# Down projection, hand-over between the two column halves: weight look-ahead, ordering of weight low parts, and the time of the last first-half combinations

A Trainium2 kernel in Tile, reviewed for correctness before it was run.

## The reference

~~~python
import jax, jax.numpy as jnp
from jax import lax
import numpy as np
D_MODEL = 1024
BATCH = 1
SEQ = 512
DEPTH = 1
CHUNK = 128
RET_HEADS = 4
RET_DK = 128
RET_DV = 256
RET_QK_W = RET_HEADS * RET_DK
RET_V_W = RET_HEADS * RET_DV
SGU_GROUPS = 4
SGU_W = 1024
SGU_GW = SGU_W // SGU_GROUPS
D_FF = 2816
CONV_W = 3
ROPE_BASE = 10000.0
EPS = 1e-6
IN_SPLITS = (RET_QK_W, RET_QK_W, RET_V_W, RET_V_W, SGU_W, SGU_W, D_MODEL, D_MODEL)
IN_W = sum(IN_SPLITS)
kernel_name = "hybrid_retention_sgu_convffn_block"
def _rmsnorm(x, g):
    xf = x.astype(jnp.float32)
    y = xf * lax.rsqrt(jnp.mean(xf * xf, axis=-1, keepdims=True) + EPS)
    return (y * g.astype(jnp.float32)).astype(x.dtype)
def _layernorm(x, g=None, b=None):
    xf = x.astype(jnp.float32)
    mu = jnp.mean(xf, axis=-1, keepdims=True)
    var = jnp.mean(jnp.square(xf - mu), axis=-1, keepdims=True)
    y = (xf - mu) * lax.rsqrt(var + EPS)
    if g is not None:
        y = y * g.astype(jnp.float32) + b.astype(jnp.float32)
    return y.astype(x.dtype)
def _rotary(t):
    S, d = t.shape[1], t.shape[-1]
    half = d // 2
    inv_freq = 1.0 / (ROPE_BASE ** (jnp.arange(half, dtype=jnp.float32) / half))
    ang = jnp.arange(S, dtype=jnp.float32)[:, None] * inv_freq[None, :]
    cos = jnp.cos(ang)[None, :, None, :].astype(t.dtype)
    sin = jnp.sin(ang)[None, :, None, :].astype(t.dtype)
    t1, t2 = t[..., :half], t[..., half:]
    return jnp.concatenate([t1 * cos - t2 * sin, t1 * sin + t2 * cos], axis=-1)
def _to_chunks(t):
    B, S, H, d = t.shape
    return t.reshape(B, S // CHUNK, CHUNK, H, d).transpose(0, 3, 1, 2, 4)
def _from_chunks(t):
    B, H, N, C, d = t.shape
    return t.transpose(0, 2, 3, 1, 4).reshape(B, N * C, H, d)
def _retention_one_direction(q, k, v, log_gamma, strict):
    dt = q.dtype
    idx = jnp.arange(CHUNK, dtype=jnp.float32)
    diff = idx[:, None] - idx[None, :]
    mask = (diff > 0) if strict else (diff >= 0)
    lg = log_gamma[:, None, None]
    dmat = jnp.where(mask[None], jnp.exp(jnp.where(mask, diff, 0.0)[None] * lg), 0.0)
    s = jnp.einsum('bhncd,bhnmd->bhncm', q, k) * dmat[None, :, None].astype(dt)
    intra = jnp.einsum('bhncm,bhnme->bhnce', s, v)
    zeta = jnp.exp((CHUNK - 1.0 - idx)[None, :] * log_gamma[:, None]).astype(dt)
    xi = jnp.exp((idx + 1.0)[None, :] * log_gamma[:, None]).astype(dt)
    decay_c = jnp.exp(CHUNK * log_gamma).astype(dt)[None, :, None, None]
    kv = jnp.einsum('bhnmd,bhnme->nbhde', k, v * zeta[None, :, None, :, None])
    def step(state, kv_n):
        return decay_c * state + kv_n, state
    _, r_prev = lax.scan(step, jnp.zeros_like(kv[0]), kv)
    cross = jnp.einsum('bhncd,nbhde->bhnce', q * xi[None, :, None, :, None], r_prev)
    return intra + cross
def _retention_branch(q, k, v, g, ret_decay_logit, w_ret_o):
    B, S, _ = q.shape
    q = _rotary(q.reshape(B, S, RET_HEADS, RET_DK))
    k = _rotary(k.reshape(B, S, RET_HEADS, RET_DK)) * (RET_DK ** -0.5)
    v = v.reshape(B, S, RET_HEADS, RET_DV)
    log_gamma = jax.nn.log_sigmoid(ret_decay_logit.astype(jnp.float32))
    fwd = _retention_one_direction(_to_chunks(q), _to_chunks(k), _to_chunks(v), log_gamma[0], False)
    qb, kb, vb = (jnp.flip(t, axis=1) for t in (q, k, v))
    bwd = _retention_one_direction(_to_chunks(qb), _to_chunks(kb), _to_chunks(vb), log_gamma[1], True)
    o = _from_chunks(fwd) + jnp.flip(_from_chunks(bwd), axis=1)
    o = _layernorm(o).reshape(B, S, RET_V_W)
    return (o * jax.nn.silu(g)) @ w_ret_o
def _sgu_branch(u, sv, sgu_ln_g, sgu_ln_b, w_spatial, b_spatial, w_sgu_o):
    B, S, _ = u.shape
    u = jax.nn.gelu(u)
    sv = _layernorm(jax.nn.gelu(sv), sgu_ln_g, sgu_ln_b)
    svc = sv.reshape(B, S // CHUNK, CHUNK, SGU_GROUPS, SGU_GW)
    mixed = jnp.einsum('gpq,bnqgc->bnpgc', w_spatial, svc) + b_spatial.T[None, None, :, :, None]
    y = u * mixed.reshape(B, S, SGU_W)
    return y @ w_sgu_o
def _conv_gated_mlp(h, w_up, conv_w, conv_b, w_down):
    hid = h @ w_up
    c = hid.shape[-1]
    hid = lax.conv_general_dilated(
        hid, conv_w.reshape(CONV_W, 1, c), window_strides=(1,),
        padding=((CONV_W // 2, CONV_W // 2),),
        dimension_numbers=('NWC', 'WIO', 'NWC'), feature_group_count=c) + conv_b
    a, b = jnp.split(hid, 2, axis=-1)
    return (jax.nn.gelu(a) * b) @ w_down
def setup_inputs(seed: int = 0) -> dict:
    key = jax.random.key(seed)
    ks = jax.random.split(key, 20)
    f32 = jnp.float32
    nrm = lambda k, shape, s: jax.random.normal(k, shape, f32) * s
    gamma0 = 1.0 - 2.0 ** (-5.0 - np.arange(RET_HEADS, dtype=np.float32))
    logit0 = jnp.asarray(np.log(gamma0) - np.log1p(-gamma0), f32)
    return {
        "x": nrm(ks[0], (BATCH, SEQ, D_MODEL), 1.0),
        "g_pre_mix": 1.0 + nrm(ks[1], (D_MODEL,), 0.05),
        "w_in": nrm(ks[2], (D_MODEL, IN_W), D_MODEL ** -0.5),
        "ret_decay_logit": logit0[None, :] + nrm(ks[3], (2, RET_HEADS), 0.1),
        "sgu_ln_g": 1.0 + nrm(ks[4], (SGU_W,), 0.05),
        "sgu_ln_b": nrm(ks[5], (SGU_W,), 0.02),
        "w_spatial": nrm(ks[6], (SGU_GROUPS, CHUNK, CHUNK), CHUNK ** -0.5),
        "b_spatial": nrm(ks[7], (SGU_GROUPS, CHUNK), 0.02),
        "w_ret_o": nrm(ks[8], (RET_V_W, D_MODEL), RET_V_W ** -0.5),
        "w_sgu_o": nrm(ks[9], (SGU_W, D_MODEL), SGU_W ** -0.5),
        "w_out": nrm(ks[10], (D_MODEL, D_MODEL), D_MODEL ** -0.5),
        "g_post_mix": 1.0 + nrm(ks[11], (D_MODEL,), 0.05),
        "g_pre_ffn": 1.0 + nrm(ks[12], (D_MODEL,), 0.05),
        "w_up": nrm(ks[13], (D_MODEL, 2 * D_FF), D_MODEL ** -0.5),
        "conv_w": nrm(ks[14], (CONV_W, 2 * D_FF), CONV_W ** -0.5),
        "conv_b": nrm(ks[15], (2 * D_FF,), 0.02),
        "w_down": nrm(ks[16], (D_FF, D_MODEL), D_FF ** -0.5),
        "g_post_ffn": 1.0 + nrm(ks[17], (D_MODEL,), 0.05),
    }
def reference(x, g_pre_mix, w_in, ret_decay_logit, sgu_ln_g, sgu_ln_b, w_spatial, b_spatial,
              w_ret_o, w_sgu_o, w_out, g_post_mix, g_pre_ffn, w_up, conv_w, conv_b, w_down,
              g_post_ffn):
    for _ in range(DEPTH):
        h = _rmsnorm(x, g_pre_mix)
        proj = h @ w_in
        q, k, v, g, u, sv, a_ret, a_sgu = jnp.split(proj, list(np.cumsum(IN_SPLITS)[:-1]), axis=-1)
        y_ret = _retention_branch(q, k, v, g, ret_decay_logit, w_ret_o)
        y_sgu = _sgu_branch(u, sv, sgu_ln_g, sgu_ln_b, w_spatial, b_spatial, w_sgu_o)
        merged = jax.nn.sigmoid(a_ret) * y_ret + jax.nn.sigmoid(a_sgu) * y_sgu
        x = x + _rmsnorm(merged @ w_out, g_post_mix)
        h2 = _rmsnorm(x, g_pre_ffn)
        x = x + _rmsnorm(_conv_gated_mlp(h2, w_up, conv_w, conv_b, w_down), g_post_ffn)
    return x
_drawn_inputs = setup_inputs
def setup_inputs(seed=0):
    import zlib
    import numpy as np
    out = dict(_drawn_inputs(seed))
    spreads = {}
    factors = {'sgu_ln_b': 4.193, 'b_spatial': 4.633, 'conv_b': 3.396}
    for name, (base, spread) in spreads.items():
        noise = np.random.default_rng([zlib.crc32(name.encode()), seed]).standard_normal(out[name].shape)
        drawn = base * np.exp(spread * noise) if base else spread * noise
        out[name] = __import__('jax').numpy.asarray(drawn.astype(out[name].dtype))
    for name, factor in factors.items():
        out[name] = (out[name] * factor).astype(out[name].dtype)
    return out
~~~

## The kernel before

This version passed the check below.

Parts that the change does not touch are left out, as marked.

~~~python
from contextlib import ExitStack
import numpy as np
import concourse.bass as bass
import concourse.tile as tile
from concourse import mybir
from concourse.masks import make_identity
from concourse._compat import with_exitstack
F32 = mybir.dt.float32
F32R = mybir.dt.float32r
AF = mybir.ActivationFunctionType
ALU = mybir.AluOpType
P = 128
D = 1024
S = 512
NT = S // P
KD = D // P
DFF = 2816
NF = DFF // P
H = 4
DK = 128
DV = 256
EPS = 1e-6
NW = 146
U0, GATE0, GATE1 = 32, 40, 72
LOOK = 4
NBLK = 60
WARM = 18
RES_OUT = 6
DOWN0 = NW - NF
DP = 9
WHOLE = NF - 2 * DP
EAGER = 5
WIDE = 7
ADDED = (0, 2)
UP0 = DOWN0 - 2 * NF
EARLY = 4
COUPLES = [(i, i + 1) for i in range(4, 20, 2)]
PRE, LNG, LNB = 0, 8, 16
CW, CB = 24, 24 + 3 * 2 * NF
DEC = CB + 2 * NF
NPAR = DEC + 8
@with_exitstack
def tile_block(ctx: ExitStack, tc, xT, x, wall, par, cs, wsp, bsp, gpost, gpre, gffn, out):
    nc = tc.nc
    sb = ctx.enter_context(tc.tile_pool(name="sb", bufs=1))
    pp = ctx.enter_context(tc.tile_pool(name="pp", bufs=8, space=bass.MemoryType.PSUM))
    dp_ = ctx.enter_context(tc.tile_pool(name="dp", bufs=1, space=bass.MemoryType.DRAM))
    uid = [0]
    def nm(s):
        uid[0] += 1
        return f"{s}_{uid[0]}"
    def blk(dt=F32, n="blk", shape=(P, S)):
        return sb.tile(list(shape), dt, tag="blk", bufs=NBLK, name=nm(n))
    def two(dt=F32R, n="two"):
        return sb.tile([P, 2 * S], dt, tag="two", bufs=8, name=nm(n))
    def tmp(n="tmp", shape=(P, S)):
        return sb.tile(list(shape), F32, tag="tmp", bufs=6, name=nm(n))
    def halves(n):
        return [blk(n=n), blk(n=n)]
    def small(n, w, bufs=2):
        return sb.tile([P, w], F32, tag=n, bufs=bufs, name=nm(n))
    def ps(shape=(P, S)):
        return pp.tile(list(shape), F32, tag="ps", name=nm("ps"))
    def const(n, shape):
        return sb.tile(list(shape), F32, tag=n, bufs=1, name=n)
    def copy(o, i):
        nc.scalar.activation(out=o, in_=i, func=AF.Copy)
    def as32(t):
        return t.bitcast(F32)
    def split(hi, lo, src):
        copy(hi, src)
        return nc.vector.tensor_sub(lo, src, as32(hi))
    RES1 = NW - 22 - 44
    RES0 = RES1 - RES_OUT
    FORMS = ("B11", "B21", "T1", "T2", "T3", "T4", "B22")
    units = []
    i = 0
    while i < NW:
        pair = [(f, i) for f in FORMS]
        if U0 <= i < GATE0:
            units += pair
            i += 2
        elif GATE0 <= i < GATE1:
            units += pair[:4] + [("blk", i + 2)] + pair[4:] + [("blk", i + 3)]
            i += 4
        elif i == UP0 + 2 * COUPLES[0][0]:
            for a, b in COUPLES:
                pair = [(f, UP0 + 2 * a) for f in FORMS]
                units += pair[:4] + [("blk", UP0 + 2 * b)] + pair[4:] + [("blk", UP0 + 2 * b + 1)]
            i = UP0 + 2 * COUPLES[-1][1] + 2
        elif i == DOWN0:
            for _ in range(2):
                pairs = [[("q", i + j), ("t", i + j)] for j in range(DP)]
                whole = [[("blk", i + DP)], [("blk", i + DP + 1)]]
                for u in pairs[:4] + whole[:1] + pairs[4:6] + whole[1:] + pairs[6:] if i == DOWN0 else pairs + whole:
                    units += u
                i += DP + WHOLE // 2
        else:
            units.append(("blk", i))
            i += 1
    w_ready, w_pos, w_held, w_raw, w_low = {}, [0, 0], [0], {}, {}
    def raw_tile():
        return sb.tile([P, 1024], F32, tag="raw", bufs=4, name=nm("raw"))
    def slot(n, at=0, w=1024):
        return sb.tile([P, 1088], F32R, tag="w4", bufs=9, name=nm(n))[:, at : at + w]
    def w_block(i):
        raw = raw_tile() if i else raw0
        resident = RES0 <= i < RES1
        if i > 0:
            nc.sync.dma_start(raw, wall[i])
        if resident:
            hi, lo = [], []
            for c in range(2):
                h_, l_ = blk(F32R, "wh"), blk(F32R, "wl")
                split(h_, l_, raw[:, c * S : (c + 1) * S])
                hi.append(h_)
                lo.append(l_)
        else:
            at = 48 if i >= DOWN0 else 16 if UP0 <= i < UP0 + EARLY else 0
            hi, lo = slot("wh", at), slot("wl", at)
            if i == 0:
                pieces = [slice(0, P), slice(P, S), slice(S, 2 * S)]
                for f in pieces:
                    if f.start:
                        nc.sync.dma_start(raw[:, f], wall[i, :, f])
                    (nc.vector.tensor_copy if f.start == 0 else copy)(hi[:, f], raw[:, f])
                for f in pieces:
                    nc.vector.tensor_sub(lo[:, f], raw[:, f], as32(hi[:, f]))
            else:
                split(hi, lo, raw)
        return hi, lo
    def w_form(form, i):
        if form == "B11":
            a, b = raw_tile(), raw_tile()
            nc.sync.dma_start(a, wall[i])
            nc.sync.dma_start(b, wall[i + 1])
            w_raw["B11"], w_raw["B12"] = a[:, :S], a[:, S:]
            w_raw["B22"], w_raw["B21"] = b[:, :S], b[:, S:]
        elif form == "T1":
            t = raw_tile()
            w_raw["T1"], w_raw["T2"], w_raw["T3"], w_raw["T4"] = t[:, :S], t[:, S:], w_raw["B12"], t[:, S:]
            nc.vector.tensor_add(w_raw["T1"], w_raw["B11"], w_raw["B12"])
            nc.vector.tensor_add(w_raw["T3"], w_raw["B12"], w_raw["B22"])
            nc.gpsimd.tensor_tensor(out=w_raw["T2"], in0=w_raw["T1"], in1=w_raw["B22"], op=ALU.add)
        elif form == "T4":
            nc.gpsimd.tensor_tensor(out=w_raw["T4"], in0=w_raw["T2"], in1=w_raw["B21"], op=ALU.add)
        w = slot("wf", 0, 1088)
        head = form in FORMS[:4]
        at = S + 16 if (i == GATE0 if head else i == U0) or U0 < i < GATE0 else S + 48
        hi, lo = w[:, at : at + S], w[:, 16 : S + 16]
        split(hi, lo, w_raw[form])
        return hi, lo
    def w_down(form, i):
        if form == "q":
            raw = w_raw["q"] = raw_tile()
            nc.sync.dma_start(raw, wall[i])
            raw = raw[:, : 3 * 256]
        else:
            b, raw = w_raw["q"], raw_tile()
            two = "p (n c) -> p n c"
            nc.vector.tensor_tensor(
                out=raw[:, :512].rearrange(two, n=2), in0=b[:, :512].rearrange(two, n=2),
                in1=b[:, None, 768:].to_broadcast([P, 2, 256]), op=ALU.add,
            )
            nc.vector.tensor_add(raw[:, 512:768], raw[:, :256], b[:, 256:512])
            nc.vector.tensor_add(raw[:, 768:], raw[:, 512:768], b[:, 512:768])
        w = 768 if form == "q" else 1024
        hi, lo = slot("dh", 48, w), slot("dl", 48, w)
        w_low[form, i] = split(hi, lo, raw).ins
        return hi, lo
    def w_unit(u):
        return w_block(u[1]) if u[0] == "blk" else (w_down if u[0] in "qt" else w_form)(*u)
    def w_size(u):
        return 2 if u[0] in ("blk", "q", "t") else 1
    def w_next():
        u = units[w_pos[1]]
        w_ready[w_pos[1]] = w_unit(u)
        w_pos[1] += 1
        return w_size(u)
    def w_get(look=LOOK):
        i = w_pos[0]
        w_pos[0] += 1
        room = 2 * look + (2 if w_size(units[i]) == 2 else 0)
        n = sum(w_size(u) for u in units[i : w_pos[1]])
        while w_pos[1] < len(units) and (w_pos[1] <= i or n + w_size(units[w_pos[1]]) <= max(room, 9 if look == LOOK else 0)):
            n += w_next()
        return w_ready.pop(i)
    def mm3(o, ah, al, bh, bl, start, stop):
        nc.tensor.matmul(o, ah, bh, start=start, stop=False)
        nc.tensor.matmul(o, ah, bl, start=False, stop=False)
        nc.tensor.matmul(o, al, bh, start=False, stop=stop)
    part = const("part", [P, NPAR + 16])[:, :NPAR]
    nc.scalar.dma_start(part, par)
    raw0 = raw_tile()
    nc.scalar.dma_start(raw0[:, 0:P], wall[0, :, 0:P])
    wact = const("wact", [P, 16])
    warm = blk(n="warm", shape=(P, P))
    nc.vector.memset(warm, 0.0)
    w16 = warm.bitcast(mybir.dt.bfloat16)
    copy(wact, warm[:, 0:16])
    def col(i):
        return part[:, i : i + 1]
    xh, xl, xp2, xg = [], [], [], {}
    def load_x(k):
        t = tmp("xT")
        nc.sync.dma_start(t, xT[k])
        if k % 2 == 0:
            xp2.append((two(n="xh"), two(n="xl")))
        h_, l_ = (a[:, k % 2 * S : (k % 2 + 1) * S] for a in xp2[-1])
        nc.scalar.activation(out=h_, in_=t, func=AF.Copy, scale=col(PRE + k))
        xh.append(h_)
        xl.append(l_)
        return t
    def x_low(k, t):
        nc.vector.scalar_tensor_tensor(
            out=xl[k], in0=t, scalar=col(PRE + k), in1=as32(xh[k]), op0=ALU.mult, op1=ALU.subtract
        )
    def x_scaled(k, t):
        xg[k] = blk(n="xg")
        nc.scalar.activation(out=xg[k], in_=t, func=AF.Copy, scale=col(PRE + k))
    hold = raw_tile()
    nc.vector.memset(hold[:, 0:16], 0.0)
    qk = [ps() for _ in range(8)]
    for _ in range(WARM):
        nc.tensor.matmul(qk[7][:, 0 : 2 * P], w16[:, 0:P], w16, start=True, stop=True)
    xts = []
    for k in range(KD):
        xt = load_x(k)
        xts.append(xt)
        if k:
            x_low(k, xt)
        if k == 2:
            copy(hold[:, 0:16], as32(xl[1])[:, 0:16])
        wh, wl = w_get(1 if k < 4 else LOOK)
        if k == 0:
            x_low(k, xt)
            for half in range(2):
                for a, b in ((wh, xh), (wl, xh), (wh, xl)):
                    for m in range(4 * half, 4 * half + 4):
                        nc.tensor.matmul(
                            qk[m], a[:, m * P : (m + 1) * P], b[0], start=a is wh and b is xh, stop=False
                        )
            continue
        if k > 1 and (k - 2) % 4 < 2:
            x_scaled(k - 2, xts[k - 2])
        for m in range(8):
            c = slice(m * P, (m + 1) * P)
            mm3(qk[m], wh[:, c], wl[:, c], xh[k], xl[k], False, k == KD - 1)
    T0, T1 = slice(0, 256), slice(256, 512)
    forms = {n: [] for n in ("S1", "S2", "S3", "S4")}
    def x_forms(k, a=None, b=None, forms=forms):
        a, b = a or xg[k], b or xg[k + 4]
        s_ = blk(n="xs")
        nc.vector.tensor_sub(s_[:, T0], a[:, T1], b[:, T1])
        nc.vector.tensor_sub(s_[:, T1], s_[:, T0], a[:, T0])
        nc.vector.tensor_sub(a[:, T0], a[:, T0], a[:, T1])
        nc.vector.tensor_add(a[:, T1], b[:, T0], s_[:, T1])
        for names, s_ in (("S1", "S2"), s_), (("S3", "S4"), a):
            h_, l_ = blk(F32R, "sh"), blk(F32R, "sl")
            split(h_, l_, s_)
            for n, t in zip(names, (T0, T1)):
                forms[n].append((h_[:, t], l_[:, t]))
    ident = const("ident", [P, P])
    make_identity(nc, ident)
# ... lines 265 to 276 left out
    for t in range(NT):
        for n in range(2):
# ... lines 279 to 282 left out
            )
    nc.vector.tensor_add(ss[:, :NT], ss[:, :NT], ss[:, NT : 2 * NT])
    rstd = const("rstd", [P, NT])
    rsqrt(rstd, ss[:, :NT], 1.0 / D, NT)
# ... lines 287 to 289 left out
    la, lb, lc, lg = (const(n, [P, 8]) for n in ("la", "lb", "lc", "lg"))
    v = nc.vector
    v.tensor_scalar(out=la, in0=lgt, scalar1=-1.0, scalar2=None, op0=ALU.mult)
    v.tensor_tensor(out=la, in0=la, in1=lgt, op=ALU.min)
    nc.scalar.activation(out=la, in_=la, func=AF.Exp)
    v.tensor_scalar(out=lb, in0=la, scalar1=2.0, scalar2=None, op0=ALU.add)
# ... lines 296 to 303 left out
    v.scalar_tensor_tensor(out=lc, in0=lc, scalar=1.0, in1=la, op0=ALU.add, op1=ALU.mult)
    v.tensor_scalar(out=lg, in0=lgt, scalar1=0.0, scalar2=None, op0=ALU.min)
    v.scalar_tensor_tensor(
        out=lg, in0=lc, scalar=-2.0, in1=lg, op0=ALU.mult, op1=ALU.add
    )
    v.tensor_scalar(out=lg[:, 4:8], in0=lg[:, 4:8], scalar1=-1.0, scalar2=None, op0=ALU.mult)
    raw = []
    for m in range(8):
        t = blk(n="qkraw")
        if m % 2:
            nc.vector.tensor_copy(t, qk[m])
        else:
            copy(t, qk[m])
        raw.append(t)
    rb = ps()
    for t in range(NT):
# ... lines 320 to 326 left out
    rbc = blk(n="rbc")
    copy(rbc, rb)
    copy(wst[:, 0:1], rbc[:, 0:1])
    cosr, sinr = halves("cs")
    nc.sync.dma_start(cosr, cs[0])
# ... lines 332 to 342 left out
    iota(dp.rearrange("p (i n) -> p i n", i=2), [[-P, 2], [1, 256]], 0, -1)
    clip(dn, dp, ALU.min)
    clip(dp, dp, ALU.max)
    iota(xp, [[1, S]], -255, 0)
    iota(xn, [[1, S]], -256, 0)
    clip(xp, xp, ALU.max)
    clip(xn, xn, ALU.min)
    ze = const("ze", [P, NT])
    iota(ze[:, 0:2], [[-P, 2]], 255, -1)
# ... lines 352 to 365 left out
    def rotary(m):
        a, b = blk(n="rot"), tmp("rb")
        v.tensor_mul(a, raw[m], cosr)
        v.tensor_mul(b[0:64], raw[m][64:128], sinr[64:128])
        v.tensor_mul(b[64:128], raw[m][0:64], sinr[0:64])
        v.tensor_add(a, a, b)
        return a
    def parts(src, n):
        h_, l_ = blk(F32R, n), blk(F32R, n)
        split(h_, l_, src)
        return h_, l_
    hd = {}
# ... lines 378 to 397 left out
    def t_group():
        acc = [ps() for _ in range(NT)]
        for kp in range(4):
            wh, wl = w_get()
            for t in range(NT):
                c = slice(t * P, (t + 1) * P)
                for kk in range(2):
                    k = 2 * kp + kk
                    f = slice(kk * S, (kk + 1) * S)
                    nc.tensor.matmul(acc[t], xh[k][:, c], wh[:, f], start=k == 0, stop=False)
                    nc.tensor.matmul(acc[t], xh[k][:, c], wl[:, f], start=False, stop=False)
                    nc.tensor.matmul(acc[t], xl[k][:, c], wh[:, f], start=False, stop=k == KD - 1)
            yield acc
    vh, vl = {}, {}
    def v_evac(acc, nh):
        for t in range(NT):
            h_, l_ = blk(F32R, "vh"), blk(F32R, "vl")
            nc.scalar.activation(out=h_, in_=acc[t], func=AF.Copy, scale=rstd[:, t : t + 1])
            v.scalar_tensor_tensor(
                out=l_, in0=acc[t], scalar=rstd[:, t : t + 1], in1=as32(h_),
                op0=ALU.mult, op1=ALU.subtract,
            )
# ... lines 420 to 427 left out
    def scores(h):
# ... lines 429 to 431 left out
        for c in range(2):
# ... lines 433 to 440 left out
            )
            sm.append(parts(m, "sm"))
        return sm
    def states(h):
# ... lines 445 to 454 left out
    def values(h, sm, st):
        nh, e = h // 2, slice((h % 2) * DV, (h % 2 + 1) * DV)
        xh_, xl_ = hd[h][2]
        for n2 in range(2):
# ... lines 459 to 470 left out
            for nn in range(2):
# ... lines 472 to 477 left out
                v.bn_aggr(out=mv[:, n, h, :], in_=bs)
                copy(o_sb[n, nh][:, e], oo)
        rsqrt(orstd[:, h, :], mv[:, :, h, 1], 1.0, NT)
        for n in range(NT):
# ... lines 482 to 510 left out
    ogh, ogl = [], []
    def transposed(src, hi, lo):
        for f in range(4):
            p = ps()
            for t in range(NT):
                nc.tensor.transpose(p[:, t * P : (t + 1) * P], src[t][:, f * P : (f + 1) * P], ident)
            h_, l_ = blk(F32R, "gh"), blk(F32R, "gl")
            split(h_, l_, p)
            hi.append(h_)
            lo.append(l_)
    def g_evac(acc, nh):
        for t in range(NT):
# ... lines 523 to 550 left out
    def f_block(ah, al, n, between=None):
        wh, wl = w_get()
        o = ps()
        for k in range(n):
            if between and k == n // 2:
                between()
            c = slice(k * P, (k + 1) * P)
            mm3(o, wh[:, c], wl[:, c], ah[k], al[k], k == 0, k == n - 1)
        return o
    def x_act(k, t):
        return xh[k][:, t], xl[k][:, t]
    class Pair:
# ... lines 563 to 566 left out
        def product(self, b, act, first, w=None):
            wh, wl = w or w_get()
            o = self.b[b][:, T0]
            for k in range(4):
                c = slice(k * P, (k + 1) * P)
                h_, l_ = act(k)
                for n, (w_, a_) in enumerate(((wh, h_), (wh, l_), (wl, h_))):
                    nc.tensor.matmul(
                        o, w_[:, c], a_, start=first and k == n == 0, stop=k == 3 and n == 2,
                        skip_group_check=True,
                    )
            return o
        def x(self, first, t):
            return lambda k: self.act(first + k, t)
        def s(self, n):
            return lambda k: self.forms[n][k]
        def part1(self):
            c0, c1 = self.t
            o = self.product(0, self.x(0, T0), True)
            copy(c0[:, T0], o)
            o = self.product(1, self.x(4, T0), True)
            v.tensor_add(c0[:, T0], o, c0[:, T0])
            self.product(2, self.s("S1"), True)
            o = self.product(0, self.s("S2"), False)
            copy(c1[:, T0], o)
            if self.scale is not None:
                v.tensor_mul(c0[:, T0], c0[:, T0], self.scale[:, T0])
        def part2(self):
            c0, c1 = self.t
            o = self.product(0, self.s("S3"), False)
            copy(c1[:, T1], o)
            v.tensor_sub(c1[:, T1], self.b[2][:, T0], c1[:, T1])
            self.w = w_get(), w_get()
        def part3(self):
            c0, c1 = self.t
            o = self.product(0, self.x(4, T1), False, self.w[0])
            if self.scale is None:
                copy(c0[:, T1], o)
            else:
                v.tensor_mul(c0[:, T1], o, self.scale[:, T1])
# ... lines 607 to 616 left out
    def row_sums():
        rw = ps()
        nc.tensor.matmul(rw, ones, wst, start=True, stop=True)
        copy(rws, rw)
    uT, late = [], None
    for j in range(KD // 2):
        p = Pair(AF.Gelu_apprx_tanh, lambda: blk(n="u"), scale=rbc)
        p.part1()
        if late:
# ... lines 626 to 633 left out
    def mix(j):
# ... lines 635 to 659 left out
        h_, l_ = blk(F32R, "yh"), blk(F32R, "yl")
        split(h_, l_, uT[j])
        yh.append(h_)
        yl.append(l_)
    def gated_pair(ah, al, late=None):
        p = Pair(AF.Sigmoid, lambda: tmp("sig"), scale=rbc)
        p.part1()
        if late:
            late.part3()
        o = [f_block(ah, al, KD)]
        p.part2()
        o.append(f_block(ah, al, KD, p.part3))
        return zip(o, p.t)
    r = []
    for j in range(KD // 2):
        for o, t in gated_pair(ogh, ogl, late if j == 0 else None):
            b = blk(n="r")
            v.tensor_mul(b, o, t)
            r.append(b)
        mix(2 * j)
        mix(2 * j + 1)
    mh, ml = [], []
    for j in range(KD // 2):
        for i, (o, t) in enumerate(gated_pair(yh, yl)):
            v.tensor_mul(t, o, t)
            nc.gpsimd.tensor_tensor(out=t, in0=t, in1=r[2 * j + i], op=ALU.add)
            h_, l_ = blk(F32R, "mh"), blk(F32R, "ml")
            split(h_, l_, t)
            mh.append(h_)
            ml.append(l_)
    def bcast(src, n):
        t = halves(n)
# ... lines 692 to 694 left out
    class Down:
        def __init__(self, ah, al, nk, res):
            self.a, self.nk, self.res = (ah, al), nk, res
            self.acc = [[ps(), ps()] for _ in range(NT)]
            for k in range(nk - res):
                wh, wl = w_get()
                for t in range(NT):
                    for n in range(2):
                        f = slice(n * S, (n + 1) * S)
                        self.mms(t, k, n, wh[:, f], wl[:, f])
            self.held = [w_get() for _ in range(res)]
        def mms(self, t, k, n, bh, bl):
            c = slice(t * P, (t + 1) * P)
# ... lines 708 to 712 left out
        def finish(self, t, n):
            for i, (wh, wl) in enumerate(self.held):
                self.mms(t, self.nk - self.res + i, n, wh[n], wl[n])
            return self.acc[t][n]
    def mean_square(q, i, p):
# ... lines 718 to 729 left out
    x1 = [[dp_.tile([P, S], F32, tag=f"x1_{t}{n}", name=f"x1_{t}{n}") for n in range(2)] for t in range(NT)]
    def norms(t, acc):
# ... lines 732 to 739 left out
        for n in range(2):
# ... lines 741 to 746 left out
            nc.gpsimd.dma_start(x1[t][n], xt[n])
            if n == 0 and t in ADDED:
                nc.gpsimd.dma_start(out[t, :, 0:S], xt[0])
        return xt, q
    def scaled(xt, q):
        sc, _ = row_scale(q)
        zs = []
        for n in range(2):
# ... lines 755 to 757 left out
            )
            zs.append(z)
        return zs
    def turn(t, zs):
        g, c = t // 2, slice((t % 2) * P, (t % 2 + 1) * P)
        raws = []
        for n in range(2):
# ... lines 765 to 767 left out
            for i in range(2):
                hi, lo = (h[2 * n + i][:, :, t * P : (t + 1) * P] for h in (h2h, h2l))
                raw = h2r[g][2 * n + i].rearrange("p (i n) -> p i n", i=2)[:, :, c]
                pf = p[:, 2 * i * P : 2 * (i + 1) * P].rearrange("p (i n) -> p i n", i=2)
                copy(hi, pf)
                low = v.tensor_sub(lo, pf, as32(hi))
                raws.append((raw, pf))
        for raw, pf in raws:
            copy(raw, pf)
        return low
    def h2(k, t):
        return tuple(h[k // 2][:, k % 2, t] for h in (h2h, h2l))
    h2forms = {n: [None] * 4 for n in ("S1", "S2", "S3", "S4")}
    def h2_parts(n, i, src):
        h_, l_ = blk(F32R, "sh"), blk(F32R, "sl")
        split(h_, l_, src)
        for j in range(2):
            f = slice(j * 256, (j + 1) * 256)
# ... lines 786 to 794 left out
    def h2_block(w, o, q, between=None):
        wh, wl = w
        for k in range(KD):
            if between and k == KD // 2:
                between()
            c = slice(k * P, (k + 1) * P)
            mm3(o[:, q], wh[:, c], wl[:, c], *h2(k, q), k == 0, k == KD - 1)
    def up_block(between=None):
        (wh, wl), o = w_get(), ps()
        for k in range(KD):
            if between and k == KD // 2:
                between()
            c = slice(k * P, (k + 1) * P)
            mm3(o, wh[:, c], wl[:, c], *h2(k, slice(0, S)), k == 0, k == KD - 1)
        return o
    early_w, early_o = [], []
    def early(e, q, between=None):
        if q == 0:
            early_w.append(w_get(1))
            early_o.append(ps())
        h2_block(early_w[e], early_o[e], (T0, T1)[q], between)
    dn_ = Down(mh, ml, KD, RES_OUT)
    zs = {}
    for t in range(NT):
# ... lines 819 to 821 left out
        if t == 3:
            with tc.issue_after(low.ins):
                zs[2] = scaled(*xq)
        acc.append(dn_.finish(t, 1))
        xq = norms(t, acc)
        if t != 2:
# ... lines 828 to 830 left out
    for e in range(1, EARLY):
        early(e, 0, (lambda: turn(3, zs[3])) if e == EARLY - 1 else None)
    for e in range(EARLY):
        early(e, 1)
# ... lines 835 to 849 left out
    def gated(ca, cb):
        nc.scalar.activation(out=ca, in_=ca, func=AF.Gelu_apprx_tanh)
        gp.append(blk(n="gp"))
        v.tensor_mul(gp[-1], ca, cb)
    def two_parts(t, wide=False):
        if wide:
            w = two(n="fw")
            h_, l_ = w[:, :S], w[:, S:]
        else:
            h_, l_ = blk(F32R, "fh"), blk(F32R, "fl")
        split(h_, l_, t)
        return h_, l_
    def down_forms(j):
        a, b = gp[2 * j], gp[2 * j + 1]
        first = blk(F32R, "fa")
        split(first[:, T0], first[:, T1], a[:, T0])
        s_ = blk(n="fs")
        v.tensor_sub(s_[:, T0], a[:, T1], b[:, T1])
        v.tensor_sub(s_[:, T1], s_[:, T0], a[:, T0])
        v.tensor_sub(a[:, T0], a[:, T0], a[:, T1])
        v.tensor_add(a[:, T1], b[:, T0], s_[:, T1])
        bh, bl = two_parts(b, j >= WIDE)
        sh, sl = two_parts(s_, j >= WIDE)
        th, tl = two_parts(a, j >= WIDE)
        dforms.append({
            "A11": (first[:, T0], first[:, T1]), "A12": (bh[:, T0], bl[:, T0]), "A22": (bh[:, T1], bl[:, T1]),
            "S1": (sh[:, T0], sl[:, T0]), "S2": (sh[:, T1], sl[:, T1]),
            "S3": (th[:, T0], tl[:, T0]), "S4": (th[:, T1], tl[:, T1]),
        })
    def tile_done(i, o):
        gated(*(conv(t, 2 * i + s_) for s_, t in enumerate(o)))
        if i < COUPLES[-1][1]:
            if i in (7, 11, 13, 17):
                down_forms(len(dforms))
        elif len(dforms) < EAGER:
            down_forms(len(dforms))
    couples = dict(COUPLES)
    i = 0
    while i < NF:
        if i in couples:
            p = Pair(None, lambda: tmp("c"), h2, h2forms)
            p.part1()
            o = [up_block()]
            p.part2()
            o.append(up_block(p.part3))
            tile_done(i, p.t)
            tile_done(i + 1, o)
            i += 2
        else:
            o = []
            for e in (2 * i, 2 * i + 1):
                o.append(early_o[e] if e < EARLY else up_block())
            if i < 2:
                h2_sums(i)
                w_next()
            tile_done(i, o)
            i += 1
    UNITS = (("q", 0, "A11"), ("q", 2, "A12"), ("q", 1, "S4"), ("t", 0, "S1"), ("t", 2, "S2"), ("t", 1, "S3"), ("t", 3, "A22"))
    M1, M2, M3, M5, M6, M7, M4, M8 = range(8)
    whole = []
    def products(m, j, steps={}, lead=False):
        for n, (unit, at, act) in enumerate(UNITS):
            if n in (0, 3):
                wh, wl = w_get()
            if j == 0 and n not in m:
                m[n] = ps()
            f = slice(at * 256, (at + 1) * 256)
            ah, al = dforms[j][act]
            for t in range(2):
                c = slice(t * P, (t + 1) * P)
                o = m[n][:, t * 256 : (t + 1) * 256]
                for i, (a_, w_) in enumerate(((ah, wh), (ah, wl), (al, wh))):
                    first = j == t == i == 0
                    cuts = (0, 16, 256) if lead and first and n == 0 else (0, 256)
                    for p, q in zip(cuts, cuts[1:]):
                        nc.tensor.matmul(
                            o[:, p:q], a_[:, c], w_[:, f][:, p:q], start=first and p == 0,
                            stop=j == DP - 1 and i == 2 and n not in (M2, M3, M4), skip_group_check=True,
                        )
            steps.get(n, lambda: None)()
    def add_whole(m, t, g, w, last=False, banks=(0, 1)):
        wh, wl = w
        c = slice(t * P, (t + 1) * P)
        for n in banks:
            b = ((M2, M3), (M4, M8))[t // 2][n]
            o = m[b][:, (t % 2) * 256 : (t % 2 + 1) * 256]
            for k in range(2):
                f = slice(k * S + n * 256, k * S + (n + 1) * 256)
                ah, al = whole[2 * g + k]
                for i, (a_, w_) in enumerate(((ah, wh), (ah, wl), (al, wh))):
                    nc.tensor.matmul(
                        o, a_[:, c], w_[:, f], start=b == M8 and t == 2 and g == k == i == 0,
                        stop=last and k == 1 and i == 2, skip_group_check=True,
                    )
    m = {}
    m[M8] = ps()
    later = (("w", 0), ("w", 1), ("f", 5), ("w", 2), ("f", 6), ("w", 3), ("f", 7), ("f", 8))
    c11, c12, c21, c22 = c4 = [blk(n="c") for _ in range(4)]
    e1, e3, uu, yy = tmp("e1"), tmp("e3"), tmp("uu"), tmp("yy")
    def after7():
        v.tensor_add(e1, m[M7], uu)
        v.tensor_sub(yy, m[M5], e1)
        v.tensor_sub(c12, m[M5], uu)
    def after4():
        v.tensor_add(c21, m[M4], e1)
        v.tensor_add(c12, c12, e3)
        v.tensor_add(c22, c22, yy)
    steps = {
        M1: lambda: copy(e1, m[M1]),
        M2: lambda: v.tensor_add(c11, m[M2], e1),
        M3: lambda: copy(e3, m[M3]),
        M6: lambda: v.tensor_add(uu, m[M6], e1), M7: after7, M4: after4,
    }
    for j in range(DP):
        products(m, j, steps if j == DP - 1 else {}, True)
        if j + 1 < DP:
            with tc.issue_after(w_low["t", DOWN0 + j + 1]):
                for kind, i in {0: later[:1], 1: later[1:3], 2: later[3:4], 3: later[4:6], 4: later[6:7], 5: later[7:]}.get(j, ()):
                    if kind == "w":
                        whole.append(two_parts(gp[2 * DP + i], i > 1))
                    else:
                        down_forms(i)
        if j in (3, 5):
            w = w_get()
            for t in range(NT):
                add_whole(m, t, j // 2 - 1, w, j == 5)
            if j == 5:
                copy(c22, m[M8])
    gpf = bcast(gffn, "gpf")
    qn = [small("q", 4, 4) for _ in range(NT)]
    zg = []
    def first_share(t):
        zg.append(blk(n="zg"))
        for i in range(2):
            src = c4[2 * (t // 2) + i][:, (t % 2) * 256 : (t % 2 + 1) * 256]
            j = tmp("junk")
            nc.scalar.activation(out=j[:, :256], in_=src, func=AF.Square, scale=D ** -0.5, accum_out=qn[t][:, 2 + i : 3 + i])
            v.tensor_mul(zg[t][:, i * 256 : (i + 1) * 256], src, gpf[0][:, i * 256 : (i + 1) * 256])
        v.tensor_add(qn[t][:, 0:1], qn[t][:, 2:3], qn[t][:, 3:4])
    m = {n: m[o] for n, o in ((M1, M8), (M2, M1), (M3, M2), (M5, M3), (M6, M6), (M7, M5), (M4, M7), (M8, M4))}
    e1, uu, xx, yy = (blk(n="e") for _ in range(4))
    def after6():
        v.tensor_add(uu, m[M6], e1)
        v.tensor_sub(xx, m[M5], uu)
    def after7():
        v.tensor_add(uu, m[M7], uu)
        v.tensor_sub(yy, m[M5], uu)
    steps = {M1: lambda: copy(e1, m[M1]), M6: after6, M7: after7}
    for j in range(DP):
        products(m, j, steps if j == DP - 1 else {})
        if 1 < j < 2 + NT:
            first_share(j - 2)
    ww = [w_get(), w_get()]
    def rows(t, sc, z, xt, some=(0, 1, 2)):
        last = t == NT - 1
        if t in ADDED and 0 in some:
            o = blk(n="o")
            nc.scalar.activation(out=o, in_=z[0], func=AF.Copy, scale=sc)
            nc.gpsimd.dma_start(out[t, :, 0:S], o, accum_op=ALU.add)
        for i, (a, b) in enumerate(((0, 512), (512, 768), (768, 1024)) if last else ((0, 512), (512, 1024))):
            if i not in some or a == 0 and t in ADDED:
                continue
            f = slice(a % S, a % S + b - a)
            o = z[a // S][:, f]
            v.scalar_tensor_tensor(
                out=o, in0=o, scalar=sc, in1=xt[a // S][:, f], op0=ALU.mult, op1=ALU.add
            )
            (nc.scalar if last and i == 1 else nc.sync).dma_start(out[t, :, a:b], o)
    wait = None
    for t in (0, 2, 1, 3):
        last = t == NT - 1
        xt = halves("x1")
        for n in range(1 if t in ADDED else 0, 2):
            nc.sync.dma_start(xt[n], x1[t][n])
        if last:
            for n in range(2):
                for g in range(2):
                    add_whole(m, t, g, ww[g], g == 1, (n,))
        else:
            for g in range(2):
                add_whole(m, t, g, ww[g], g == 1)
        z, zs_ = blk(n="z"), blk(n="zs")
        for i, (b, e) in enumerate((((M2, e1), (M3, xx)), ((M4, uu), (M8, yy)))[t // 2]):
            f, h = slice((t % 2) * 256, (t % 2 + 1) * 256), slice(i * 256, (i + 1) * 256)
            v.tensor_add(z[:, h], m[b][:, f], e[:, f])
            if last:
                mean_square(qn[t], 2 - i, z[:, h])
                v_last = v.tensor_mul(zs_[:, h], z[:, h], gpf[1][:, h])
                if i == 0:
                    v.tensor_add(qn[t][:, 0:1], qn[t][:, 0:1], qn[t][:, 2:3])
                    with tc.issue_after(v_last.ins):
                        rows(*wait, (0,))
        if not last:
            mean_square(qn[t], 1, z)
            v.tensor_mul(zs_, z, gpf[1])
        sc, qs = row_scale(qn[t])
        with tc.issue_after(qs.ins):
            if wait:
                rows(*wait, (1,) if last else (0, 1))
        wait = (t, sc, (zg[t], zs_), xt)
    rows(*wait)
def _parts(a, n, w):
    k = a.shape[0] // P
    return a.reshape(k, P, n, w).transpose(2, 1, 0, 3).reshape(n, P, k * w)
def _rows(a):
    return a.reshape(a.shape[0] // P, P, a.shape[1])
def _pairs(a):
    return a.reshape(4, 2, P, S).transpose(0, 2, 1, 3).reshape(4, P, 2 * S)
# ... lines 1058 to 1073 left out
def _quads(a):
    b = a.reshape(DP, 2, P, 2, 256)
    return np.concatenate([b[:, 0, :, 0], b[:, 1, :, 1], b[:, 1, :, 0], b[:, 0, :, 1]], -1)
def _down(a):
    r = 2 * DP * P
    return np.concatenate([
        p for n in range(2) for c in [a[:, n * S : (n + 1) * S]]
# ... lines 1081 to 1090 left out
def kernel(**inputs):
# ... lines 1092 to 1095 left out
    w = i["w_in"]
    q, k, vv, g, u, sv, ar, asg = np.split(w, [512, 1024, 2048, 3072, 4096, 5120, 6144], axis=1)
    up = i["w_up"]
    wall = np.concatenate([
# ... lines 1100 to 1131 left out
    args = [
        nc.dram_tensor(n, a.shape, mybir.dt.from_np(a.dtype), kind="ExternalInput").ap()
        for n, a in arrays.items()
    ]
    o = nc.dram_tensor("out", (NT, P, D), F32, kind="ExternalOutput").ap()
    with tile.TileContext(nc) as tc:
        tile_block(tc, *args, o)
    r = run_bass_kernel_spmd(nc, [arrays], core_ids=[0])
    return r.results[0]["out"].reshape(1, S, D)
~~~

## The change

The change shortens the stretch between the two seven-product passes of the down projection. The combinations that ran after the last product of the first half move from the end of the first pass to just after the first step of the second pass. Low parts of weights prepared in that window are queued on VectorE behind the subtraction that forms `c12`, so the banks the second pass needs are drained first. The look-ahead is capped at nine slots in the last step of the first pass, so that no weight unit waits there for a slot.

~~~diff
--- before.py
+++ after.py
@@ -97,9 +97,9 @@
                 i += DP + WHOLE // 2
         else:
             units.append(("blk", i))
             i += 1
-    w_ready, w_pos, w_held, w_raw, w_low = {}, [0, 0], [0], {}, {}
+    w_ready, w_pos, w_held, w_raw, w_low, w_behind = {}, [0, 0], [0], {}, {}, []
     def raw_tile():
         return sb.tile([P, 1024], F32, tag="raw", bufs=4, name=nm("raw"))
     def slot(n, at=0, w=1024):
         return sb.tile([P, 1088], F32R, tag="w4", bufs=9, name=nm(n))[:, at : at + w]
@@ -165,9 +165,14 @@
             nc.vector.tensor_add(raw[:, 512:768], raw[:, :256], b[:, 256:512])
             nc.vector.tensor_add(raw[:, 768:], raw[:, 512:768], b[:, 512:768])
         w = 768 if form == "q" else 1024
         hi, lo = slot("dh", 48, w), slot("dl", 48, w)
-        w_low[form, i] = split(hi, lo, raw).ins
+        if w_behind:
+            copy(hi, raw)
+            with tc.issue_after(w_behind[0]):
+                nc.vector.tensor_sub(lo, raw, as32(hi))
+        else:
+            w_low[form, i] = split(hi, lo, raw).ins
         return hi, lo
     def w_unit(u):
         return w_block(u[1]) if u[0] == "blk" else (w_down if u[0] in "qt" else w_form)(*u)
     def w_size(u):
@@ -176,14 +181,14 @@
         u = units[w_pos[1]]
         w_ready[w_pos[1]] = w_unit(u)
         w_pos[1] += 1
         return w_size(u)
-    def w_get(look=LOOK):
+    def w_get(look=LOOK, most=99):
         i = w_pos[0]
         w_pos[0] += 1
         room = 2 * look + (2 if w_size(units[i]) == 2 else 0)
         n = sum(w_size(u) for u in units[i : w_pos[1]])
-        while w_pos[1] < len(units) and (w_pos[1] <= i or n + w_size(units[w_pos[1]]) <= max(room, 9 if look == LOOK else 0)):
+        while w_pos[1] < len(units) and (w_pos[1] <= i or n + w_size(units[w_pos[1]]) <= min(most, max(room, 9 if look == LOOK else 0))):
             n += w_next()
         return w_ready.pop(i)
     def mm3(o, ah, al, bh, bl, start, stop):
         nc.tensor.matmul(o, ah, bh, start=start, stop=False)
@@ -909,9 +914,9 @@
     whole = []
     def products(m, j, steps={}, lead=False):
         for n, (unit, at, act) in enumerate(UNITS):
             if n in (0, 3):
-                wh, wl = w_get()
+                wh, wl = w_get(most=9 if lead and j == DP - 1 else 99)
             if j == 0 and n not in m:
                 m[n] = ps()
             f = slice(at * 256, (at + 1) * 256)
             ah, al = dforms[j][act]
@@ -948,18 +953,18 @@
     e1, e3, uu, yy = tmp("e1"), tmp("e3"), tmp("uu"), tmp("yy")
     def after7():
         v.tensor_add(e1, m[M7], uu)
         v.tensor_sub(yy, m[M5], e1)
-        v.tensor_sub(c12, m[M5], uu)
+        w_behind.append(v.tensor_sub(c12, m[M5], uu).ins)
     def after4():
-        v.tensor_add(c21, m[M4], e1)
+        v.tensor_add(c21, m1[M4], e0)
         v.tensor_add(c12, c12, e3)
         v.tensor_add(c22, c22, yy)
     steps = {
         M1: lambda: copy(e1, m[M1]),
         M2: lambda: v.tensor_add(c11, m[M2], e1),
         M3: lambda: copy(e3, m[M3]),
-        M6: lambda: v.tensor_add(uu, m[M6], e1), M7: after7, M4: after4,
+        M6: lambda: v.tensor_add(uu, m[M6], e1), M7: after7,
     }
     for j in range(DP):
         products(m, j, steps if j == DP - 1 else {}, True)
         if j + 1 < DP:
@@ -985,8 +990,9 @@
             j = tmp("junk")
             nc.scalar.activation(out=j[:, :256], in_=src, func=AF.Square, scale=D ** -0.5, accum_out=qn[t][:, 2 + i : 3 + i])
             v.tensor_mul(zg[t][:, i * 256 : (i + 1) * 256], src, gpf[0][:, i * 256 : (i + 1) * 256])
         v.tensor_add(qn[t][:, 0:1], qn[t][:, 2:3], qn[t][:, 3:4])
+    m1, e0 = m, e1
     m = {n: m[o] for n, o in ((M1, M8), (M2, M1), (M3, M2), (M5, M3), (M6, M6), (M7, M5), (M4, M7), (M8, M4))}
     e1, uu, xx, yy = (blk(n="e") for _ in range(4))
     def after6():
         v.tensor_add(uu, m[M6], e1)
@@ -996,8 +1002,11 @@
         v.tensor_sub(yy, m[M5], uu)
     steps = {M1: lambda: copy(e1, m[M1]), M6: after6, M7: after7}
     for j in range(DP):
         products(m, j, steps if j == DP - 1 else {})
+        if j == 0:
+            w_behind.clear()
+            after4()
         if 1 < j < 2 + NT:
             first_share(j - 2)
     ww = [w_get(), w_get()]
     def rows(t, sc, z, xt, some=(0, 1, 2)):
~~~

## The check

The check is the build for the chip, then a run in the instruction-level simulator with its race detector on. The run must end, and the outputs must be finite and agree with the reference within bounds. The ways it can end:

A. it passes
B. a data race: two accesses to the same memory (SBUF, PSUM or DRAM) that nothing orders, a PSUM bank conflict among them
C. a semaphore race: a wait that different increments can meet, or an increment or clear that is not ordered with a wait and can change what the wait sees
D. deadlock or hang: instructions wait on each other for ever, whether the build finds the cycle, the simulator stops, or the run times out
E. NaN or inf turns up in an output or on the way
F. wrong values: finite, but they differ from the reference by more than the check allows
G. a read of memory that was never written or still holds another tile's data, or an access out of bounds
H. the build refuses the kernel: no space, an operand or instruction that the hardware rules do not allow, or a check of the builder such as low-precision accumulation
I. the chip stops the program with an error

## The review, before the run

**The moved combination, `after4`.** It used to run as the M4 step of `products` at j = 8 of the first pass. It now runs after `products(m, 0, ...)` of the second pass. Between those points the function rebinds names: `m1, e0 = m, e1`, then a new `m`, then `e1, uu, xx, yy = (blk(n="e") for _ in range(4))`. `after4` is a closure over variables of `tile_block`, so it reads each name's value at the time of the call. Its names, one by one:
- `m1[M4]` and `e0` are saved before the rebinding, so the line for `c21` uses the old bank and the old `e1`. Right.
- `c12`, `c21`, `c22` and `e3` are never rebound. Right.
- `yy` is rebound and has no saved copy. `v.tensor_add(c22, c22, yy)` therefore names the second half's `yy`, a fresh `blk` tile.

The fresh `yy` gets its only write from the second `after7`, `v.tensor_sub(yy, m[M5], uu)`, which runs as a step at j = DP - 1 = 8. The read comes after j = 0, eight trips earlier in program order, and no earlier instruction writes that tile. Tile can only make the later write wait for the read; it has no producer to order before the read.

The old `yy`, a `tmp` tile holding M5 - e1, is written in the first `after7` and then read by nobody. The tag `blk` has 60 slots in heavy rotation since the start of the kernel, so the new tile's bytes would be an earlier tile's leftovers. The simulator refuses such a read. The builder might stop even earlier for the same cause. This is the place that deserves the least trust.

**PSUM banks.** Second-pass M1, M2, M3, M5, M6, M7 and M4 go to the old M8, M1, M2, M3, M6, M5 and M7. Those are drained by `copy(c22, m[M8])`, the `e1` copy, the `c11` add, the `e3` copy, the `uu` add and `after7`. Old M4 becomes the new M8, first written by `add_whole` at t = 2 after the whole loop. The late read of `m1[M4]` is therefore ahead of the overwrite, and Tile orders the two. Safe.

**Weight slots.** Tag `w4` has 9 slots and every down unit takes 2.
- At the last first-pass `q`, four units are counted (8); a fifth makes 10 > 9, so nothing is fetched.
- At the last `t`, three units are counted (6) and `q1` of the next half brings it to 8.
- The second pass's first get adds `t1` and `q2`, reaching 10. The tenth tile waits for an older slot; the first three products release `q0`, and they need only banks already drained. No cycle.

**`w_behind`.** It is filled in the first `after7` (n = 5 at j = 8), after the last first-pass `w_get` (n = 3). Only the two gets of second-pass j = 0 see it, then it is cleared. Both ends of the edge are on VectorE, and the `c12` subtraction precedes the low parts in program order. The matmuls it waits for use weights fetched earlier. No circular wait.

**`w_low`.** The keys used are `("t", DOWN0 + 1)` to `("t", DOWN0 + 8)`, all made while `w_behind` is empty. No missing key.

**`tmp` slots.** Old `e1` and `e3` live a little longer, at most four of six slots. `first_share` asks for `junk` only from j = 2, after `after4`. Safe.

**Order into `first_share`.** It reads `c4` from j = 2, after `after4` in program order, so the dependencies are tracked.

**Numerics.** Even if the stale read were let through, `c22` would get unrelated data in place of M5 - e1, so rows 256–511 of columns 256–511 would be wrong.

Chances: A 2, B 1, C 0, D 3, E 3, F 3, G 82, H 6, I 0.

Forecast: G

## The result

The version read memory that it had not written, or went out of bounds.

~~~text
RuntimeError: Attempt to read data for sbuf tensor e_1333_7975 (id: 1154) accessed memory that's potentially conflicting with
  - fh_1053_6198 (line 53, id: 906)
~~~

## The repair

A later version passed the same check. Against the failing version:

~~~diff
--- before.py
+++ after.py
@@ -949,19 +949,19 @@
     m = {}
     m[M8] = ps()
     later = (("w", 0), ("w", 1), ("f", 5), ("w", 2), ("f", 6), ("w", 3), ("f", 7), ("f", 8))
     c11, c12, c21, c22 = c4 = [blk(n="c") for _ in range(4)]
     e1, e3, uu, yy = tmp("e1"), tmp("e3"), tmp("uu"), tmp("yy")
     def after7():
         v.tensor_add(e1, m[M7], uu)
         v.tensor_sub(yy, m[M5], e1)
         w_behind.append(v.tensor_sub(c12, m[M5], uu).ins)
-    def after4():
+    def after4(yy=yy):
         v.tensor_add(c21, m1[M4], e0)
         v.tensor_add(c12, c12, e3)
         v.tensor_add(c22, c22, yy)
     steps = {
         M1: lambda: copy(e1, m[M1]),
         M2: lambda: v.tensor_add(c11, m[M2], e1),
         M3: lambda: copy(e3, m[M3]),
         M6: lambda: v.tensor_add(uu, m[M6], e1), M7: after7,
     }
~~~

## Why

**The fault.** `after4` is a closure in `tile_block`. Its line `v.tensor_add(c22, c22, yy)` looks `yy` up when it is called, not when it is defined.

Before the change, `after4` ran as the M4 step at j = 8 of the first pass. At that moment `yy` was the `tmp` tile from `e1, e3, uu, yy = tmp("e1"), tmp("e3"), tmp("uu"), tmp("yy")`. The first `after7` had just filled it with `v.tensor_sub(yy, m[M5], e1)`.

The change calls `after4()` after `products(m, 0, ...)` of the second pass. In between stands `e1, uu, xx, yy = (blk(n="e") for _ in range(4))`. The change saved two of the names that the half-way point rebinds, with `m1, e0 = m, e1`, and rewrote the `c21` line to use them. The third rebound name that `after4` reads, `yy`, was not saved.

**Order of events in the failing version.**
1. First pass, j = 8: the first `after7` writes the old `yy`. Nothing reads it afterwards.
2. `yy` is rebound to a new `blk` tile with the name stem `e`.
3. Second pass, j = 0: `after4` adds the new `yy` into `c22`. No instruction has written that tile.
4. Second pass, j = 8: the second `after7` gives the tile its only write, `v.tensor_sub(yy, m[M5], uu)`.

The read comes eight trips before the write in program order, so no producer exists for it to wait on.

**The message.** It reports a read of `e_1333_7975` that touches memory of `fh_1053_6198`. Tiles named `e` with a number come from `blk(n="e")`. Tiles named `fh` come from `h_, l_ = blk(F32R, "fh"), blk(F32R, "fl")` in `two_parts`. Both carry the tag `blk`, so they share its 60 slots. The simulator found the bytes still belonging to the `fh` tile and refused the read.

The number 1333 does not by itself say which of the four `e` tiles it is. The code does: `e1` is written by `copy(e1, m[M1])`, and `uu` and `xx` by `after6`, each before its first read. Only `yy` is read first.

**The repair.** One line does it: `def after4(yy=yy):`. The default is evaluated at the definition, after the four `tmp` tiles are made and before the rebinding, so `after4` keeps the old tile whenever it is called. The read then follows the write in the first `after7`, which the dependency tracking can order. `c22` receives M5 − e1 again, the same sum as in the version before the change.

This is a cure and not a silencing: the operand is now the right tile. The diff has no other changed line. The delayed call, the cap of nine, `w_behind`, `m1` and `e0` all remain in the version that passed, so none of them is enough to cause the failure; the late call did harm because `yy` was not saved for it.

**Not settled.** The message does not say whether the `fh` tile still had readers to come when the read was tried. It also does not show what values the check would have seen had the read been let through.

## On a chip

By the code it would do harm: the add would take whatever the slot held, here most likely parts of an earlier activation, into `c22`, and the output would be wrong with no wait to prevent it. That rests on the code and the message; nothing shown says that the chip itself refuses such a read, and the failing version was not run on a chip.

## The review in hindsight

The review was right, in cause and in letter. The deciding step was to list every name that `after4` reads and ask of each whether it is rebound before the late call. That left `yy` as the only rebound name without a saved copy, and its single write was then counted to j = 8 against a read after j = 0.

One flaw is in the numerics line. It limits the damage to "rows 256–511 of columns 256–511". `first_share` also squares `c22` into `qn[t][:, 3:4]` and adds that into `qn[t][:, 0:1]`, from which `row_scale(qn[t])` makes the factor for the whole row. For t = 2 and t = 3 the wrong sum would therefore scale all columns of those rows.

The review left open that the build might stop first. The message instead reports a refused read of data, as its main line foresaw.

## What to carry to other kernels

When a call to a Python closure is moved past a point where names are rebound, list every free name in its body and check each against the rebinding; saving some of them is not enough. Bind the tiles at the definition, as `def after4(yy=yy):` does, when the call is meant to use the tiles of that time. A tile that is written and then read by nobody, beside a new tile that is read before its first write, is a sign of such a mix-up.
